# A change to a kernel

A Trainium2 kernel in raw Bass. Each change is traced through the code before it is run; then its result is given, and at the end why.

## The inputs

From the reference program:

~~~python
D_MODEL = 1024
BATCH = 1
SEQ = 256
DEPTH = 2
N_MIXERS = 3
BLOCK = 128
RMS_EPS = 1e-6
SWA_HEADS = 16
SWA_KV_HEADS = 2
SWA_HEAD_DIM = 64
SWA_WINDOW = 128
REL_BUCKETS = 32
REL_MAX_DIST = 128
SB_HEADS = 16
SB_HEAD_DIM = 64
MLA_HEADS = 16
MLA_NOPE_DIM = 64
MLA_ROPE_DIM = 32
MLA_V_DIM = 64
MLA_Q_RANK = 384
MLA_KV_RANK = 256
ROPE_THETA = 10000.0
FFN_DIM = 2816
N_EXPERTS = 8
TOP_K = 2
EXPERT_DIM = 3584
kernel_name = 'hybrid_swa_stickbreak_mla_moe_trunk'
_drawn_inputs = setup_inputs
def setup_inputs(seed: int = 0) -> dict:
    key = jax.random.key(seed)
    ks = jax.random.split(key, 24)
    f32 = jnp.float32
    nA, nB, nC = _n_layers_of(0), _n_layers_of(1), _n_layers_of(2)
    n_dense, n_moe = len(range(0, DEPTH, 2)), len(range(1, DEPTH, 2))
    def w(k, shape, fan_in):
        return jax.random.normal(k, shape, f32) * (fan_in ** -0.5)
    def gain(k, shape):
        return 1.0 + 0.02 * jax.random.normal(k, shape, f32)
    qkv_a = (SWA_HEADS + 2 * SWA_KV_HEADS) * SWA_HEAD_DIM
    mla_down = MLA_Q_RANK + MLA_KV_RANK + MLA_ROPE_DIM
    return {
        'x': jax.random.normal(ks[0], (BATCH, SEQ, D_MODEL), f32),
        'rel_bias': 0.5 * jax.random.normal(ks[1], (REL_BUCKETS, SWA_HEADS), f32),
        'attn_norm': gain(ks[2], (DEPTH, D_MODEL)),
        'ffn_norm': gain(ks[3], (DEPTH, D_MODEL)),
        'final_norm': gain(ks[4], (D_MODEL,)),
        'swa_w_qkv': w(ks[5], (nA, D_MODEL, qkv_a), D_MODEL),
        'swa_b_qkv': 0.02 * jax.random.normal(ks[6], (nA, qkv_a), f32),
        'swa_sinks': 0.5 * jax.random.normal(ks[7], (nA, SWA_HEADS), f32),
        'swa_w_o': w(ks[8], (nA, SWA_HEADS * SWA_HEAD_DIM, D_MODEL), SWA_HEADS * SWA_HEAD_DIM),
        'sb_w_qkv': w(ks[9], (nB, D_MODEL, 3 * SB_HEADS * SB_HEAD_DIM), D_MODEL),
        'sb_w_o': w(ks[10], (nB, SB_HEADS * SB_HEAD_DIM, D_MODEL), SB_HEADS * SB_HEAD_DIM),
        'mla_w_down': w(ks[11], (nC, D_MODEL, mla_down), D_MODEL),
        'mla_q_norm': gain(ks[12], (nC, MLA_Q_RANK)),
        'mla_w_uq': w(ks[13], (nC, MLA_Q_RANK, MLA_HEADS * (MLA_NOPE_DIM + MLA_ROPE_DIM)), MLA_Q_RANK),
        'mla_kv_norm': gain(ks[14], (nC, MLA_KV_RANK)),
        'mla_w_ukv': w(ks[15], (nC, MLA_KV_RANK, MLA_HEADS * (MLA_NOPE_DIM + MLA_V_DIM)), MLA_KV_RANK),
        'mla_w_o': w(ks[16], (nC, MLA_HEADS * MLA_V_DIM, D_MODEL), MLA_HEADS * MLA_V_DIM),
        'ffn_w_gate': w(ks[17], (n_dense, D_MODEL, FFN_DIM), D_MODEL),
        'ffn_w_up': w(ks[18], (n_dense, D_MODEL, FFN_DIM), D_MODEL),
        'ffn_w_down': w(ks[19], (n_dense, FFN_DIM, D_MODEL), FFN_DIM),
        'moe_router': w(ks[20], (n_moe, D_MODEL, N_EXPERTS), D_MODEL),
        'moe_w_gate': w(ks[21], (n_moe, N_EXPERTS, D_MODEL, EXPERT_DIM), D_MODEL),
        'moe_w_up': w(ks[22], (n_moe, N_EXPERTS, D_MODEL, EXPERT_DIM), D_MODEL),
        'moe_w_down': w(ks[23], (n_moe, N_EXPERTS, EXPERT_DIM, D_MODEL), EXPERT_DIM),
    }
def setup_inputs(seed=0):
    import zlib
    import numpy as np
    out = dict(_drawn_inputs(seed))
    spreads = {}
    factors = {'final_norm': 2.872, 'swa_sinks': 5.349}
    for name, (base, spread) in spreads.items():
        noise = np.random.default_rng([zlib.crc32(name.encode()), seed]).standard_normal(out[name].shape)
        drawn = base * np.exp(spread * noise) if base else spread * noise
        out[name] = __import__('jax').numpy.asarray(drawn.astype(out[name].dtype))
    for name, factor in factors.items():
        out[name] = (out[name] * factor).astype(out[name].dtype)
    return out
~~~

## The kernel

This version passes the check below. Parts that the changes do not touch are left out, as marked.

~~~python
from contextlib import ExitStack
import numpy as np
import concourse.bass as bass
from concourse import mybir
F32 = mybir.dt.float32
F32R = mybir.dt.float32r
I32 = mybir.dt.int32
U32 = mybir.dt.uint32
ALU = mybir.AluOpType
ACT = mybir.ActivationFunctionType
AX = mybir.AxisListType
P = 128
SEQ, D = 256, 1024
TB = SEQ // P
DT = D // P
HALF = 512
DH = D // HALF
H, HD = 16, 64
FT = H * HD // P
KV = 2
WINDOW = 128
GROUP = 4
# ... lines 23 to 25 left out
E, EDIM = 8, 3584
BT = HALF // P
QUAD = 32
GROUPS = P // QUAD
CHUNKS = 3
CAP = CHUNKS * QUAD
SPAN = EDIM // GROUPS
BLOCKS = EDIM // P
TURNS = BLOCKS // 2
PART = SPAN // 2
SPAN_TILES = SPAN // P
OUT = D // GROUPS
FILL_ORDER = (0, 1, 8, 9, 2, 3, 4, 5, 6, 7)
SLOTS = len(FILL_ORDER)
AREA_SLOTS = 4
SLOT = EDIM
LOADS = 2 * DT + 2 * GROUPS
LIGHT = (1, 3, 5, 7)
LIGHT_CHUNKS = 2
LIGHT_CAP = LIGHT_CHUNKS * QUAD
HEAVY_BEFORE = E - len(LIGHT)
RANKS = [LIGHT.index(n) + HEAVY_BEFORE if n in LIGHT else n - sum(m < n for m in LIGHT) for n in range(E)]
BEFORE_LOOP = E - 2
PASSES = 1 + -(-(SEQ - LIGHT_CAP) // LIGHT_CAP)
# ... lines 50 to 55 stand in the diff
    return i * light + HEAVY_BEFORE * (heavy - light)
QKV_TILES = (H + 2 * KV) * HD // P
OTHERS = QKV_TILES + 2 * DT
EPS = 1e-6
SCALE = HD ** -0.5
# ... lines 61 to 64 left out
NORM_ORDER = [(tb, dh) for dh in range(DH) for tb in range(TB)]
HALF_T = DT // 2
RAW = 7
SPLIT = 3
FFN_BLOCKS = -(-FFN_TILES // BT)
def block_order(blocks):
    order = []
# ... lines 72 to 76 left out
        kind, b = name[1:]
        return kind != "down" and b < FFN_BLOCKS - 1 and (kind, b) != ("gate", 0)
    return name in (("q1", 1), ("k1", 0), ("k1", 1))
def unit_ends():
    ends, at = [], {}
    def add(name, *keys):
        at[name] = len(ends)
# ... lines 84 to 87 left out
    for kind, b in block_order(FFN_BLOCKS):
# ... lines 89 to 107 left out
    kind = LOAD_ENDS[m]
# ... lines 109 to 111 left out
def parted(i):
    return not isinstance(i, int) or i >= E - 1
# ... lines 114 to 130 left out
C_IDENT, C_TRI, C_BEFORE, C_FLIP, C_IOTA = 0, P, 2 * P, 3 * P, 4 * P
# ... lines 132 to 147 left out
    for tb in range(TB):
# ... lines 149 to 164 left out
class Uses:
    def __init__(self):
        self.at, self.fills, self.frees, self.next = {}, [0] * 8, [0] * 8, 0
    def use(self, key, bank=None, counted=True):
        if bank is None:
            bank = self.next
            self.next = (bank + 1) % 8
        self.at[key] = (bank, self.fills[bank], self.frees[bank])
# ... lines 173 to 188 left out
        for half in range(2):
            u.use(("s1", g, half), banks[half])
        for half in range(2):
            u.use(("s0", g, half), banks[2 + half])
    def swa_transposes(g, banks):
        for t, bank in enumerate(banks):
# ... lines 195 to 205 left out
    for tb, bank in enumerate((4, 5)):
        u.use(("wo0", 0, tb), bank)
    u.use(("oT0", 1), 6)
    for tb, bank in enumerate((2, 7)):
# ... lines 210 to 215 left out
        for j, bank in enumerate(banks):
# ... lines 217 to 220 left out
        for kind in ("gate", "up"):
# ... lines 222 to 228 left out
    for tb in range(TB):
        for dh in range(DH):
# ... lines 231 to 234 left out
    for j, bank in ((2, 6), (3, 2)):
# ... lines 236 to 242 left out
        for half in range(2):
            u.use(("z", b, half), 2 * (b % 2) + half)
    for vh in range(2):
        for tb in range(TB):
# ... lines 247 to 249 left out
    for dh in range(DH):
        for tb in range(TB):
# ... lines 252 to 260 left out
    for kind in ("g", "u"):
# ... lines 262 to 265 left out
    for part in range(2):
# ... lines 267 to 274 left out
USES, FILLS, FREES = plan()
# ... lines 276 to 283 left out
    return (key if isinstance(key, str) else key[0]) in IN_LOOP
class Steps:
    def __init__(self, engine, sem):
        self.engine, self.sem, self.n, self.i, self.each = engine, sem, 0, None, 0
# ... lines 288 to 290 left out
    def settle(self):
        self.engine.wait_ge(self.sem, self.n if self.i is None else self.i * self.each + self.n)
# ... lines 293 to 300 left out
def build(nc, a):
    ctx = ExitStack()
    with ctx:
        def sb(name, shape, dt=F32):
            return ctx.enter_context(nc.sbuf_tensor(name, shape, dt))
# ... lines 306 to 313 left out
        work = free_later[:, TB * D + 4096:TB * D + 4096 + 4608]
# ... lines 315 to 321 left out
        columns = sb("columns", [P, OTHERS])
# ... lines 323 to 330 left out
        w0 = 2 * KV * HD
# ... lines 332 to 353 left out
        order_rank = sb("order_rank", [P, E])
        item_expert = sb("item_expert", [P, E], I32)
        pcol = sb("pcol", [P, TB, 1])
        top = sb("top", [P, TB, E])
# ... lines 358 to 366 stand in the diff
        with nc.sbuf_tensor("split_area", [P, split_size + input_size + 6 * HALF], F32R) as split_area:
            pass
        late_area = sb("late_area", [P, split_size + input_size + 6 * HALF])
        def place_of(area, n):
# ... lines 371 to 374 left out
        inT = split_area[:, split_size:split_size + input_size].rearrange("p (a t s) -> p a t s", a=2, t=DT)
# ... lines 376 to 379 left out
        slots = ([raw_area[:, n * SLOT:(n + 1) * SLOT] for n in range(AREA_SLOTS)]
                 + [late_area[:, n * pitch:n * pitch + SLOT] for n in range(AREA_SLOTS)]
                 + [free_later[:, n * SLOT:(n + 1) * SLOT] for n in range(2)])
        spare = [late_area[:, n * pitch + SLOT:(n + 1) * pitch] for n in range(AREA_SLOTS)]
# ... lines 384 to 389 left out
        before = consts[:, C_BEFORE:C_BEFORE + P]
        flip = consts[:, C_FLIP:C_FLIP + P]
        iota = consts[:, C_IOTA:C_IOTA + SEQ]
# ... lines 393 to 401 left out
        w0 = split_size + input_size
# ... lines 403 to 406 left out
        w0 = (2 * TB + 2) * E * E
# ... lines 408 to 418 left out
        w0 = 3 * P * GROUP
        score = [area.rearrange("p (a k) -> p a k", a=GROUP) for area in
                 (early_h[:, :, :].rearrange("p t d -> p (t d)")[:, 0:w0], work[:, 0:w0], work[:, w0:2 * w0])]
        probs = work[:, 2 * w0:3 * w0]
# ... lines 423 to 428 left out
        soft = [pair(work, 4 + n) for n in range(2)]
        stick = ([pair(early_h[:, :, :].rearrange("p t d -> p (t d)"), n) for n in range(2)] + [pair(work, n) for n in range(4)]
                 + soft)
        fail_high = [pair(hid, 2 * n) for n in range(2)]
        fail_low = [pair(hid, 2 * n + 1) for n in range(2)]
        f_silu = work[:, 0:2 * HALF]
        f_prod = work[:, 2 * HALF:4 * HALF]
        f_gate = work[:, 4 * HALF:6 * HALF]
# ... lines 437 to 451 stand in the diff
        last_rows_full = sem("last_rows_full")
        loads_used = sem("loads_used")
        scattered = sem("scattered")
        hidden_ready = sem("hidden_ready")
        x_added = sem("x_added")
        place_back_ready = sem("place_back_ready")
# ... lines 458 to 522 left out
        def begin(pe, key, i=None):
            b, _, n = USES[key]
            if looped(key):
                pe.wait_ge(psum_free[b], ahead_of(i, FREES[b], LIGHT_FREES[b]) + (n - none_back(b, i)))
            elif n > 0:
                pe.wait_ge(psum_free[b], n)
            return bank[:, b, :]
        def filled(ins, key):
            ins.then_inc(psum_full[USES[key][0]], 1)
        def full(eng, key, i=None):
            b, n, _ = USES[key]
            eng.wait_ge(psum_full[b], ahead_of(i, FILLS[b], LIGHT_FILLS[b]) + (n + 1 - none_back(b, i)) if looped(key) else n + 1)
            return bank[:, b, :]
        def freed(ins, key):
            ins.then_inc(psum_free[USES[key][0]], 1)
        def taken(eng, key, i=None):
            b, _, n = USES[key]
            eng.wait_ge(psum_free[b], ahead_of(i, FREES[b], LIGHT_FREES[b]) + (n + 1 - none_back(b, i)) if looped(key) else n + 1)
# ... lines 541 to 552 left out
        for kind in ("gate", "up"):
            for n in range(2):
                narrow[AT[("ffn", kind, FFN_BLOCKS - 1)] + n] = FFN - (FFN_BLOCKS - 1) * HALF
        def make_high(act, n):
# ... lines 557 to 561 left out
            nc.scalar.copy(high[n % SPLIT][:, :, 0:c], raw[r][:, :, 0:c]).then_inc(high_done, 1)
        def make_high_halves(act, n):
            r, c = n % RAW, narrow.get(n, HALF)
            act.wait_ge(raw_full[r], 16)
            for part, signal in ((0, half_high), (1, high_done)):
                tiles = slice(part * HALF_T // 2, (part + 1) * HALF_T // 2)
                nc.scalar.copy(high[n % SPLIT][:, tiles, 0:c], raw[r][:, tiles, 0:c]).then_inc(signal, 1)
        def make_low_halves(dve, n, halves):
            r, c = n % RAW, narrow.get(n, HALF)
            for part, made, signal in ((0, half_high, half_low), (1, high_done, low_done)):
                dve.wait_ge(made, halves if part == 0 else n + 1)
                tiles = slice(part * HALF_T // 2, (part + 1) * HALF_T // 2)
                nc.vector.tensor_tensor(low[n % SPLIT][:, tiles, 0:c], raw[r][:, tiles, 0:c],
                                        high[n % SPLIT][:, tiles, 0:c].bitcast(F32), ALU.subtract).then_inc(signal, 1)
# ... lines 576 to 580 left out
        def make_low_half(dve, n, part):
            dve.wait_ge(high_done, n + 1)
            tiles = slice(part * HALF_T // 2, (part + 1) * HALF_T // 2)
            ins = nc.vector.tensor_tensor(low[n % SPLIT][:, tiles, :], raw[n % RAW][:, tiles, :],
                                          high[n % SPLIT][:, tiles, :].bitcast(F32), ALU.subtract)
            if part == 1:
# ... lines 587 to 593 left out
        def by_rows(slot):
            return slot[:, :, :].rearrange("p (t c) n -> p t (c n)", c=DH)
        def probabilities(engine, g):
            s = score[g % 3]
            for tb, c0, c1 in ((1, 0, 2 * P), (0, 2 * P, 3 * P)):
                inv = inverse[:, g % 3, tb, :].unsqueeze(2).to_broadcast([P, GROUP, c1 - c0])
# ... lines 600 to 608 stand in the diff
        @block.sync
        def _(sp):
            for tb in range(TB):
                sp.dma_start(x[:, tb, :], a["x"][0, tb * P:(tb + 1) * P, :]).then_inc(x_loaded[tb], 16)
# ... lines 613 to 616 left out
            def row_half(n, w, k, c0, c1):
                r0 = k * HALF_T * P
                load(n, raw[n % RAW][:, :, 0:c1 - c0],
                     w[r0:r0 + HALF_T * P, c0:c1].rearrange("(t p) n -> p t n", p=P))
            def columns(n, w, c0, c1):
                for k in range(2):
                    row_half(n + k, w, k, c0, c1)
# ... lines 624 to 634 left out
            def rows(n, w, r0, r1):
# ... lines 636 to 671 left out
            def expert_loads(e, i):
                for m in range(LOADS):
# ... lines 674 to 685 left out
                    c0 = (m - 2 * DT) * SLOT
                    if m == LOADS - 1 and parted(i):
                        sp.dma_start(slot[:, 0:SLOT - D], w[:, c0:c0 + SLOT - D]).then_inc(arrived, 16)
                        sp.dma_start(slot[:, SLOT - D:SLOT], w[:, c0 + SLOT - D:c0 + SLOT]).then_inc(last_rows_full, 16)
                        continue
                    sp.dma_start(slot, w[:, c0:c0 + SLOT]).then_inc(arrived, 16)
# ... lines 692 to 703 left out
            for tb in range(TB):
                for dh in range(DH):
                    if (tb, dh) == (1, 1):
                        sp.wait_ge(half_scaled, 1)
                    else:
                        sp.wait_ge(h_ready, TB * GROUPS * (len(NORMS) - 1 - LATE) + DH * tb + dh + 1)
                    cols = slice(dh * HALF, (dh + 1) * HALF)
                    sp.dma_start(a["out"][0, tb * P:(tb + 1) * P, cols], h[:, tb, cols]).then_inc(stored, 16)
            sp.wait_ge(stored, 16 * TB * DH)
        @block.gpsimd
        def _(pool):
# ... lines 715 to 726 left out
            pool.dma_start(kv_bias[:, :], a["swa_b_qkv"][0:1, H * HD:].to_broadcast([P, 2 * KV * HD])).then_inc(kv_bias_loaded, 16)
# ... lines 728 to 743 left out
            nc.gpsimd.tensor_tensor(router[:, :, 0:E], router[:, :, 0:E],
                                    gains[3].unsqueeze(2).to_broadcast([P, DT, E]), ALU.mult).then_inc(router_ready, 1)
# ... lines 746 to 752 left out
        def _(act):
            def load_gain(k):
                name, layer = NORMS[k]
                row = a[name].rearrange("(o d) -> o d", o=1) if layer is None else a[name][layer:layer + 1]
                act.dma_start(gain_row[:, :], row.to_broadcast([P, D])).then_inc(gain_loaded, 16)
# ... lines 758 to 809 left out
            def input_part_high(name, j):
                b = full(act, (name, j))
                nc.scalar.copy(inT_high[:, 2 * j:2 * j + 2, :].rearrange("p t s -> p (t s)"), b).then_inc(input_high_ready, 1)
# ... lines 813 to 884 left out
            act.dma_start(final_gain[:, :], a["final_norm"].rearrange("(o d) -> o d", o=1).to_broadcast([P, D])).then_inc(
                final_gain_loaded, 16)
            def ffn_high(b):
                cols = 2 * HALF if b < FFN_BLOCKS - 1 else HALF
# ... lines 889 to 896 left out
                nc.scalar.copy(hidden(b)[0], f_prod[:, 0:cols]).then_inc(f_high_ready, 1)
            for kind, b in block_order(FFN_BLOCKS):
                if kind == "gate" and whole_depth(("ffn", kind, b)):
                    for c in range(2):
                        split_to(AT[("ffn", kind, b)] + c + SPLIT)
                        act.wait_ge(gate_scaled, 2 * (b - 1) + c + 1)
                        cols = slice(c * HALF, (c + 1) * HALF)
                        nc.scalar.activation(f_silu[:, cols], f_gate[:, cols], ACT.Silu).then_inc(silu_done, 1)
                    continue
                split_to(end(("ffn", kind, b)) + (1 if (kind, b) == ("down", FFN_BLOCKS - 1) else SPLIT - 1))
                if kind == "gate":
                    for c in range(2 if b < FFN_BLOCKS - 1 else 1):
                        taken(act, ("fg", b, c))
                        cols = slice(c * HALF, (c + 1) * HALF)
                        nc.scalar.activation(f_silu[:, cols], f_gate[:, cols], ACT.Silu).then_inc(silu_done, 1)
# ... lines 912 to 957 left out
            def routed_part(j):
                b = full(act, ("xT", j))
                freed(nc.scalar.copy(routed[:, 2 * j:2 * j + 2, :].rearrange("p t s -> p (t s)"), b), ("xT", j))
            norm(3, added("wo1"), lambda: (routed_part(1), routed_part(3)))
            nc.scalar.preload_act_table(ACT.Exp)
            act.wait_ge(gap_ready, 1)
# ... lines 964 to 982 stand in the diff
                item(n)
            act.wait_ge(items_ready, 1)
            items = act.value_load(n_items[0:1, 0:1], min_val=E, max_val=PASSES * E)
            with act.Fori(E - 1, items) as i:
# ... lines 987 to 989 left out
            for tb in range(TB):
                for dh in range(DH):
                    act.wait_ge(x_added, tb * DH + dh + 1)
# ... lines 993 to 996 left out
            nc.scalar.mul(h[:, 1, HALF:D], x_gained[1], rstd[:, k, 1:2]).then_inc(half_scaled, 1)
        @block.vector
        def _(dve):
# ... lines 1000 to 1006 left out
            def add_to_x(key, tb, dh, i=None, scale=None):
                b = full(dve, key, i)
                part = x[:, tb, dh * HALF:(dh + 1) * HALF]
# ... lines 1010 to 1018 left out
            def norm(k, name=None, unit=None):
                def sum_of_halves(tb, sums):
                    dve.wait_ge(sumsq_ready, sums)
                    V.tensor_tensor(total_sq[:, tb:tb + 1], sumsq[:, tb, 0:1], sumsq[:, tb, 1:2],
                                    ALU.add).then_inc(total_sq_ready, 1)
# ... lines 1024 to 1029 left out
                def scaled(tb, quarters=range(GROUPS)):
                    for q in quarters:
                        rows, gain = [v.rearrange("p (t q f) -> p q t f", q=GROUPS, f=QUAD)[:, q, :, :]
# ... lines 1033 to 1059 left out
            def input_part_low(name, j):
                inputs[0] += 1
                dve.wait_ge(input_high_ready, inputs[0])
                part = slice(2 * j, 2 * j + 2)
# ... lines 1064 to 1074 left out
            def row_scales(k, unit=None):
                dve.wait_ge(sumsq_ready, TB * DH * (k + 1))
                V.tensor_tensor(total_sq[:, :], sumsq[:, :, 0], sumsq[:, :, 1], ALU.add).then_inc(total_sq_ready, TB)
# ... lines 1078 to 1090 left out
            def late_norm(k, name, unit, early, scales=(None, None)):
                def add(dh, tb):
# ... lines 1093 to 1141 left out
            freed(V.tensor_copy(columns[:, :], b[:, 0:OTHERS]), "columns")
# ... lines 1143 to 1230 left out
            for kind, b in block_order(FFN_BLOCKS):
                if whole_depth(("ffn", kind, b)):
                    for c in range(2):
# ... lines 1234 to 1239 left out
                        else:
# ... lines 1241 to 1244 left out
                            V.tensor_tensor(f_prod[:, cols], f_silu[:, cols], f_up[:, cols], ALU.mult).then_inc(prod_ready, 1)
# ... lines 1246 to 1257 left out
                if kind == "up":
                    for c in range(2 if b < FFN_BLOCKS - 1 else 1):
# ... lines 1260 to 1263 left out
                        cols = slice(c * HALF, (c + 1) * HALF)
# ... lines 1265 to 1291 left out
            def clamp(b):
# ... lines 1293 to 1296 left out
                V.tensor_scalar(soft[b % 2], bank[:, lo:lo + 2, 0:3 * P], SOFT_TOP, None, ALU.min).then_inc(clamped_ready, 1)
            def soft_plus(b):
                lo = 2 * (b % 2)
                dve.wait_ge(soft_ready, b + 1)
                V.tensor_tensor(soft[b % 2], bank[:, lo:lo + 2, 0:3 * P], soft[b % 2], ALU.max).then_inc(fail_ready, 1)
# ... lines 1302 to 1372 left out
            V.tensor_tensor(R[6], R[1], R[4], ALU.add).then_inc(picks_ready, 1)
# ... lines 1374 to 1381 left out
            def at_pass(n):
                return slice(n % E, n % E + 1) if isinstance(n, int) else bass.ds(n & (E - 1), 1)
            def choose(e):
                steps.mark(V.tensor_copy(pcol[:, :, :], posm[:, :, e]))
                steps.settle()
                for tb in range(TB):
                    ins = V.tensor_scalar(place[:, tb, :], iota[:, 1:CAP + 1], pcol[:, tb, :], None, ALU.is_equal)
# ... lines 1389 to 1391 left out
            def choose_weights(e):
                weights_of(comb[:, :, e])
            def slots_spread():
                steps.settle()
# ... lines 1396 to 1417 stand in the diff
                here = posm[:, :, at_pass(i)]
                steps.mark(V.tensor_scalar(here, here, -float(chunks(i) * QUAD), None, ALU.add))
                choose(at_pass(i + 1))
                choose_weights(at_pass(i + 1))
                p = full(dve, "next", i)
# ... lines 1423 to 1443 stand in the diff
                                     order_key[:, :].unsqueeze(2).to_broadcast([P, E, E]), ALU.is_gt))
                link(V.tensor_reduce(order_rank[:, :], item_at[:, :, :], axis=AX.X, op=ALU.add))
                link(V.tensor_tensor(item_at[:, :, :], order_rank[:, :].unsqueeze(1).to_broadcast([P, E, E]),
                                     rank_row.unsqueeze(2).to_broadcast([P, E, E]), ALU.is_equal))
                rows = [P, 2 * TB + 2, E, E]
                link(V.tensor_tensor(item_parts[:, :, :, :], by_expert[:, :, :].unsqueeze(2).to_broadcast(rows),
                                     item_at[:, :, :].unsqueeze(1).to_broadcast(rows), ALU.mult))
                link(V.tensor_reduce(by_item[:, :, :], item_parts[:, :, :, :], axis=AX.X, op=ALU.add))
# ... lines 1452 to 1457 left out
                link(V.tensor_reduce(crowd[:, PASSES + 1:PASSES + 2], crowd[:, 1:PASSES + 1], axis=AX.X, op=ALU.add))
                V.tensor_copy(n_items[:, 0:1], crowd[:, PASSES + 1:PASSES + 2])
                V.tensor_scalar(n_items[:, 1:2], crowd[:, PASSES + 1:PASSES + 2], -float(BEFORE_LOOP), None,
                                ALU.add).then_inc(items_ready, 1)
# ... lines 1462 to 1470 left out
            link(V.tensor_tensor(first_comb, R[7], R[8], ALU.add))
            weights_of(first_comb[:, :, 0:1])
            b = full(dve, ("first gather", 1))
            freed(V.tensor_copy(gathered[1], b[:, 0:4 * CAP].rearrange("p (t s) -> p t s", t=4)), ("first gather", 1))
            b = full(dve, "first slots")
            freed(V.tensor_copy(next_slots[0:CAP, :], b[0:CAP, 0:3]), "first slots")
            taken(dve, "first slots")
# ... lines 1478 to 1481 left out
            dve.wait_ge(items_ready, 1)
            items = dve.value_load(n_items[0:1, 0:1], min_val=E, max_val=PASSES * E)
            with dve.Fori(E - 1, items) as i:
                steps.loop(i, E - 1, 7)
# ... lines 1486 to 1492 stand in the diff
                V.tensor_tensor(total_sq[:, tb:tb + 1], sumsq[:, tb, 0:1], sumsq[:, tb, 1:2],
                                ALU.add).then_inc(total_sq_ready, 1)
            def root_inverse(tb):
                dve.wait_ge(root_ready, TB * k + tb + 1)
                V.reciprocal(rstd[:, k, tb:tb + 1], root[:, tb:tb + 1]).then_inc(rstd_ready, 1)
            def half_scaled_here(tb, dh):
                cols = slice(dh * HALF, (dh + 1) * HALF)
                V.scalar_tensor_tensor(h[:, tb, cols], x[:, tb, cols], rstd[:, k, tb:tb + 1], final_gain[:, cols],
# ... lines 1501 to 1510 left out
            dve.wait_ge(x_added, TB * DH)
# ... lines 1512 to 1515 left out
            V.tensor_tensor(x_gained[1], x[:, 1, HALF:D], final_gain[:, HALF:D], ALU.mult).then_inc(half_gained, 1)
# ... lines 1517 to 1520 left out
        def _(pe):
            def mm(out, lhsT, rhs, start, stop, **kw):
                return nc.tensor.matmul(out, lhsT, rhs, start=start, stop=stop, **kw)
# ... lines 1524 to 1573 left out
            def tokens(tb):
                return slice(tb * P, (tb + 1) * P)
# ... lines 1576 to 1593 left out
            def by_features(keys, n0, between=None, middle=None):
                for k in range(2):
                    w = unit(n0 + k)
                    for j, key in enumerate(keys):
                        b = begin(pe, key) if k == 0 else bank[:, USES[key][0], :]
                        for s in range(2):
                            for t in range(HALF_T):
                                cols = slice((2 * j + s) * P, (2 * j + s + 1) * P)
# ... lines 1602 to 1611 left out
            def by_features_deep(keys, n0, middle=None, between=None):
                for c in range(2):
                    w = unit(n0 + c)
                    wh, wl = by_tiles(w[0]), by_tiles(w[1])
                    for s in range(2):
# ... lines 1617 to 1619 left out
                        for t in range(DT):
                            inputs(t, every)
                            cols = slice(s * P, (s + 1) * P)
# ... lines 1623 to 1647 left out
                filled(nc.tensor.transpose(b[:, 0:OTHERS], other_rows, ident[0:OTHERS, 0:OTHERS]), "columns")
# ... lines 1649 to 1813 left out
            def sb_scores(n):
# ... lines 1815 to 1823 left out
                for half in range(2):
                    diagonal = z[half].rearrange("p (k s) -> p k s", k=TB)[:, :, 0:P]
                    ins = mm(diagonal, mask_scale[:, :], mask_tri[:, :].unsqueeze(1).to_broadcast([P, TB, P]), False, False,
                             skip_group_check=True)
# ... lines 1828 to 1844 left out
            def sb_sums(n):
                pe.wait_ge(fail_high_ready, n + 1)
                pe.wait_ge(fail_low_ready, n + 1)
                for half in range(2):
                    b = bank[:, USES[("z", n, half)][0], :]
                    parts = (fail_high[n % 2][:, half, :], fail_low[n % 2][:, half, :])
# ... lines 1851 to 1912 left out
            for t in range(DT):
# ... lines 1914 to 1916 left out
                ins = mm(b[j * QUAD:(j + 1) * QUAD, 0:SEQ], router[:, t, :], routed[:, t, :], t < 4, t >= 4,
                         skip_group_check=True)
# ... lines 1919 to 1921 left out
            for tb in range(TB):
                ins = mm(b[:, tb * E:(tb + 1) * E], quad_logits[:, tokens(tb)], fold, tb == 0, tb == TB - 1,
                         skip_group_check=True)
# ... lines 1925 to 1932 left out
            def quad(j):
                return slice(j * QUAD, (j + 1) * QUAD)
            def gather(name, cap, i=None):
                outs = [begin(pe, (name, part), i) for part in range(2)]
                for tb in range(TB):
                    if i is None:
                        pe.wait_ge(h_ready, GROUPS * (tb + 1))
                    for part in range(2):
                        for n in range(HALF_T):
                            for q in range(GROUPS):
                                c0 = q * OUT + (part * HALF_T + n) * QUAD
# ... lines 1944 to 1947 left out
            def slot_sums(key, i=None):
                b = begin(pe, key, i)
                for tb in range(TB):
                    for c in range(CHUNKS):
                        ins = mm(b[quad(c), 0:3], place[:, tb, quad(c)], token[:, tb, :], tb == 0, tb == TB - 1,
                                 skip_group_check=True)
# ... lines 1954 to 1958 left out
            def load_done(ins, m):
                if m not in LOAD_ENDS:
                    ins.then_inc(loads_used, 1)
            def gate_or_up(kind, m0, i, k):
                def part(b, t, w):
                    key = (kind, b)
                    out = begin(pe, key, i) if t == 0 else bank[:, USES[key][0], :]
                    w = w.rearrange("p (j f r) -> p j f r", j=GROUPS, f=QUAD)
                    for j in range(GROUPS):
                        ins = mm(out[quad(j), 0:PART].rearrange("p (f r) -> p f r", f=QUAD), gathered[t // HALF_T][:, t % HALF_T, quad(b // 2)],
                                 w[:, j, :, b % 2 * TURNS:(b % 2 + 1) * TURNS], t == 0, t == DT - 1,
                                 skip_group_check=True)
# ... lines 1971 to 2028 stand in the diff
                        gather("gather", chunks(i + 1) * QUAD, i)
                    if j == 1 and begun:
                        results_back(i)
            def item(i, first=False, k=None):
                if first:
                    taken(pe, ("first gather", 0))
                else:
                    for part in range(2):
                        taken(pe, ("gather", part), i - 1)
                gate_or_up("g", 0, i, k)
                pe.wait_ge(place_ready, i + 2)
                pe.wait_ge(weights_ready, i + 2)
                slot_sums("next", i)
                gate_or_up("u", DT, i, k)
# ... lines 2043 to 2059 stand in the diff
            gather("first gather", CAP)
            pe.wait_ge(weights_ready, 1)
            slot_sums("first slots")
            for n in range(E - 1):
# ... lines 2064 to 2085 left out
~~~

## The check

Each version is built for the chip and then run in the instruction-level simulator with its race detector on. The run must end, and the outputs must be finite and agree with the reference within bounds. A version can fail by a data race, a semaphore race, a deadlock, NaN or inf, wrong values, a read of memory that it has not written, or a refusal by the build. The simulator fills memory that was never written with NaN and refuses most reads of bytes that still belong to an earlier tile.

## Change 1, to the kernel above

~~~diff
--- before.py
+++ after.py
@@ -50,6 +50,8 @@
 assert LIGHT[-1] == E - 1
 def chunks(i):
     return CHUNKS if isinstance(i, int) and i % E not in LIGHT else LIGHT_CHUNKS
+def parts_order(i):
+    return [b for half in range(2) for b in range(half, 2 * chunks(i), 2)]
 def ahead_of(i, heavy, light):
     if isinstance(i, int):
         return sum(light if e in LIGHT else heavy for e in range(i))
@@ -358,9 +360,9 @@
         top_at = sb("top_at", [P, TB, E], U32)
         token = sb("token", [P, TB, 3])
         next_slots = sb("next_slots", [P, 3])
-        next_sum = sb("next_sum", [P, CHUNKS, 3])
-        slot_sum = sb("slot_sum", [P, CHUNKS, 3])
-        slot_token = sb("slot_token", [P, CHUNKS])
+        next_sum = sb("next_sum", [P, CHUNKS + 1, 3])
+        slot_sum = sb("slot_sum", [P, CHUNKS + 1, 3])
+        slot_token = sb("slot_token", [P, CHUNKS + 1])
         n_items = sb("n_items", [P, 2], I32)
         split_size = 2 * SPLIT * unit_size
         input_size = 2 * DT * SEQ
@@ -437,15 +439,16 @@
         f_up = work[:, 6 * HALF:8 * HALF]
         head_sums = [work[:, n * HALF:(n + 1) * HALF] for n in range(2)]
         w0 = 2 * SLOT - TB * D - 4096
-        act_up = work[:, w0:w0 + CHUNKS * SPAN].rearrange("p (c f) -> p c f", c=CHUNKS)
+        act_up = work[:, w0:w0 + CHUNKS * SPAN]
         w0 += CHUNKS * SPAN
-        y_sb = work[:, w0:w0 + CHUNKS * OUT].rearrange("p (c n) -> p c n", c=CHUNKS)
-        place_back = [spare[c // 2][:, c % 2 * SEQ:(c % 2 + 1) * SEQ] for c in range(CHUNKS)]
+        y_joint = work[:, w0:w0 + HALF]
+        y_third = work[:, w0 + HALF:w0 + HALF + OUT]
+        back_joint, back_third = spare[0][:, 0:SEQ], spare[0][:, SEQ:2 * SEQ]
         place = spare[1][:, SEQ:SEQ + TB * CAP].rearrange("p (t s) -> p t s", t=TB)
         gathered = [spare[2 + part][:, 0:HALF_T * CAP].rearrange("p (t s) -> p t s", t=HALF_T) for part in range(2)]
         x_gained = [kv_area[:, n * HALF:(n + 1) * HALF] for n in range(TB)]
         w0 = split_size + input_size
-        hidden_turned = late_area[:, w0:w0 + CHUNKS * SPAN].rearrange("p (c f) -> p c f", c=CHUNKS)
+        hidden_turned = late_area[:, w0:w0 + CHUNKS * SPAN]
         bank = ctx.enter_context(nc.psum_tensor("bank", [P, 8, HALF], F32))
         bias_dram = nc.dram_tensor("bias_dram", [H, 2 * WINDOW], F32)
         load_full = [sem(f"load_full{n}") for n in range(SLOTS)]
@@ -600,9 +603,15 @@
                 ins = engine.tensor_tensor(s[:, :, c0:c1], s[:, :, c0:c1], inv, ALU.mult)
             ins.then_inc(probs_ready[g], 1)
         def swiglu_part(b):
-            return act_up[:, b // 2, b % 2 * PART:(b % 2 + 1) * PART]
-        def by_rows_of_down(v):
-            return v.rearrange("p (r f) -> p r f", f=QUAD)
+            if b < 2 * LIGHT_CHUNKS:
+                joint = act_up[:, b % 2 * SPAN:(b % 2 + 1) * SPAN]
+                return joint.rearrange("p (r c f) -> p r c f", c=LIGHT_CHUNKS, f=QUAD)[:, :, b // 2, :]
+            third = act_up[:, LIGHT_CHUNKS * SPAN + b % 2 * PART:LIGHT_CHUNKS * SPAN + (b % 2 + 1) * PART]
+            return third.rearrange("p (r f) -> p r f", f=QUAD)
+        def turned_by(b):
+            if b < 2 * LIGHT_CHUNKS:
+                return slice(b % 2 * SPAN, (b % 2 + 1) * SPAN)
+            return slice(LIGHT_CHUNKS * SPAN + b % 2 * PART, LIGHT_CHUNKS * SPAN + (b % 2 + 1) * PART)
         def from_bank(p):
             return p[:, 0:PART].rearrange("p (f r) -> p r f", f=QUAD)
         block = ctx.enter_context(nc.Block())
@@ -964,19 +973,19 @@
             nc.scalar.activation(picks[:, 5, :], picks[:, 4, :], ACT.Exp).then_inc(gap_exp, 1)
             nc.scalar.preload_act_table(ACT.Silu)
             def item(i):
-                for b in range(2 * chunks(i)):
+                for b in parts_order(i):
                     p = full(act, ("g", b), i)
-                    freed(nc.scalar.activation(by_rows_of_down(swiglu_part(b)), from_bank(p), ACT.Silu), ("g", b))
+                    freed(nc.scalar.activation(swiglu_part(b), from_bank(p), ACT.Silu), ("g", b))
                 cap = chunks(i + 1) * QUAD
                 for part in range(2):
                     p = full(act, ("gather", part), i)
                     freed(nc.scalar.copy(gathered[part][:, :, 0:cap], p[:, 0:HALF_T * cap].rearrange("p (t s) -> p t s", t=HALF_T)),
                           ("gather", part))
                 p = full(act, ("y", 0), i)
-                freed(nc.scalar.copy(y_sb[:, 0:2, :], p.rearrange("p (c n) -> p c n", c=2)), ("y", 0))
+                freed(nc.scalar.copy(y_joint, p), ("y", 0))
                 if chunks(i) == CHUNKS:
                     p = full(act, ("y", 1), i)
-                    freed(nc.scalar.copy(y_sb[:, 2, :], p[:, 0:OUT]), ("y", 1))
+                    freed(nc.scalar.copy(y_third, p[:, 0:OUT]), ("y", 1))
             b = full(act, ("first gather", 0))
             freed(nc.scalar.copy(gathered[0], b[:, 0:4 * CAP].rearrange("p (t s) -> p t s", t=4)), ("first gather", 0))
             for n in range(E - 1):
@@ -1396,22 +1405,26 @@
                 for j in range(GROUPS):
                     for c in range(CHUNKS):
                         ins = V.tensor_copy(next_sum[j * QUAD:(j + 1) * QUAD, c, :], next_slots[c * QUAD:(c + 1) * QUAD, :])
+                for a in range(2):
+                    ins = V.tensor_copy(next_sum[a * HD:(a + 1) * HD, CHUNKS, :], next_slots[0:HD, :])
                 link(ins)
-            def rows_placed(parts):
+            def rows_placed(third):
                 link(V.tensor_scalar(slot_token[:, :], slot_sum[:, :, 2], -float(SEQ), float(SEQ), ALU.mult, ALU.add))
                 link(V.tensor_tensor(slot_token[:, :], slot_token[:, :], slot_sum[:, :, 0], ALU.add))
-                for c in parts:
-                    ins = V.tensor_scalar(place_back[c], iota, slot_token[:, c:c + 1], None, ALU.is_equal)
-                ins.then_inc(place_back_ready, 1)
+                if third:
+                    V.tensor_scalar(back_third, iota, slot_token[:, CHUNKS - 1:CHUNKS], None, ALU.is_equal)
+                V.tensor_scalar(back_joint, iota, slot_token[:, CHUNKS:CHUNKS + 1], None,
+                                ALU.is_equal).then_inc(place_back_ready, 1)
             def results_added(i):
-                for q in range(GROUPS):
-                    p = full(dve, ("back", q), i).rearrange("p (t n) -> p t n", t=TB)
-                    part = x[:, :, q * OUT:(q + 1) * OUT]
-                    freed(V.tensor_tensor(part, part, p, ALU.add), ("back", q))
+                for tb in range(TB):
+                    for dh in range(DH):
+                        p = full(dve, ("back", tb * DH + dh), i)
+                        part = x[:, tb, dh * HALF:(dh + 1) * HALF]
+                        freed(V.tensor_tensor(part, part, p, ALU.add), ("back", tb * DH + dh))
             def item(i, first=False):
                 if not first:
                     full(dve, ("gather", 1), i - 1)
-                    rows_placed(range(chunks(i - 1) if isinstance(i, int) else CHUNKS))
+                    rows_placed(not isinstance(i, int) or chunks(i - 1) == CHUNKS)
                 link(V.tensor_copy(slot_sum[:, :, :], next_sum[:, :, :]))
                 if chunks(i) < CHUNKS:
                     link(V.memset(slot_sum[:, chunks(i):CHUNKS, 2:3], 0.0))
@@ -1423,21 +1436,23 @@
                 freed(V.tensor_copy(next_slots[0:CAP, :], p[0:CAP, 0:3]), "next")
                 taken(dve, "next", i)
                 slots_spread()
-                for b in range(2 * chunks(i)):
+                for b in parts_order(i):
                     p = full(dve, ("u", b), i)
                     taken(dve, ("g", b), i)
                     weight = slot_sum[:, b // 2, 1:2]
-                    hidden_part = by_rows_of_down(swiglu_part(b))
+                    hidden_part = swiglu_part(b)
                     freed(V.scalar_tensor_tensor(hidden_part, from_bank(p), weight, hidden_part, ALU.mult, ALU.mult), ("u", b))
+                    if b < LIGHT_CHUNKS:
+                        continue
+                    if b < 2 * LIGHT_CHUNKS:
+                        taken(dve, ("u", b - LIGHT_CHUNKS), i)
                     taken(dve, ("u", b), i)
-                    V.transpose(hidden_turned[:, b // 2, b % 2 * PART:(b % 2 + 1) * PART],
-                                swiglu_part(b)).then_inc(hidden_ready, 1)
+                    V.transpose(hidden_turned[:, turned_by(b)], act_up[:, turned_by(b)]).then_inc(hidden_ready, 1)
                 if not first:
                     results_added(i)
             def row_added(tb, dh):
-                first = tb * GROUPS + 2 * dh
-                part = x[:, tb, dh * HALF:(dh + 1) * HALF].rearrange("p (q n) -> p q n", q=2)
-                V.tensor_tensor(part, part, bank[:, first:first + 2, 0:OUT], ALU.add).then_inc(x_added, 1)
+                part = x[:, tb, dh * HALF:(dh + 1) * HALF]
+                V.tensor_tensor(part, part, bank[:, tb * DH + dh, :], ALU.add).then_inc(x_added, 1)
             def items_ordered():
                 link(V.scalar_tensor_tensor(order_key[:, :], by_expert[:, 2 * TB, :], float(E), tie, ALU.mult, ALU.subtract))
                 link(V.tensor_tensor(item_at[:, :, :], order_key[:, :].unsqueeze(1).to_broadcast([P, E, E]),
@@ -1486,7 +1501,7 @@
                 item(i)
                 steps.end()
             steps.after(items - 1)
-            rows_placed(range(LIGHT_CHUNKS))
+            rows_placed(False)
             k = len(NORMS) - 1
             def sums_added(tb):
                 dve.wait_ge(sumsq_ready, len(NORM_ORDER) * k + DH * (tb + 1))
@@ -1971,58 +1986,73 @@
                     if t == DT - 1:
                         filled(ins, key)
                     return ins
-                joint, parts = DT if kind == "g" else DT - 2, 2 * chunks(i)
+                joint, parts = DT if kind == "g" else DT - 2, parts_order(i)
                 for t in range(joint):
                     w = load(m0 + t, i, k)
-                    for b in range(parts):
+                    for b in parts:
                         ins = part(b, t, w)
                     load_done(ins, m0 + t)
                 last = [(t, load(m0 + t, i, k)) for t in range(joint, DT)]
-                for b in range(parts):
+                for b in parts:
                     for t, w in last:
                         ins = part(b, t, w)
-                        if b == parts - 1:
+                        if b == parts[-1]:
                             load_done(ins, m0 + t)
             def results_back(i):
                 pe.wait_ge(place_back_ready, i)
                 taken(pe, ("y", 0), i - 1)
                 if not isinstance(i, int) or chunks(i - 1) == CHUNKS:
                     taken(pe, ("y", 1), i - 1 if isinstance(i, int) else E - 2)
-                parts = chunks(i - 1) if isinstance(i, int) else CHUNKS
-                outs = [begin(pe, ("back", q), i) for q in range(GROUPS)]
+                third = not isinstance(i, int) or chunks(i - 1) == CHUNKS
+                outs = [begin(pe, ("back", n), i) for n in range(TB * DH)]
                 for tb in range(TB):
-                    for c in range(parts):
-                        for q in range(GROUPS):
-                            ins = mm(outs[q][:, tb * OUT:(tb + 1) * OUT], place_back[c][quad(q), tokens(tb)],
-                                     y_sb[quad(q), c, :], (tb, c) == (0, 0), c == parts - 1, skip_group_check=True)
-                            if (tb, c) == (TB - 1, parts - 1):
-                                filled(ins, ("back", q))
+                    for dh in range(DH):
+                        rows = slice(dh * HD, (dh + 1) * HD)
+                        ins = mm(outs[tb * DH + dh], back_joint[rows, tokens(tb)], y_joint[rows, :], True, not third,
+                                 skip_group_check=True)
+                        if not third:
+                            filled(ins, ("back", tb * DH + dh))
+                for tb in range(TB if third else 0):
+                    for q in range(GROUPS):
+                        n, c0 = tb * DH + q // 2, q % 2 * OUT
+                        ins = mm(outs[n][:, c0:c0 + OUT], back_third[quad(q), tokens(tb)], y_third[quad(q), :], False,
+                                 q % 2 == 1, skip_group_check=True)
+                        if q % 2 == 1:
+                            filled(ins, ("back", n))
             def expert_down(i, begun, k):
+                third = chunks(i) == CHUNKS
+                ready = ahead_of(i, 4, 2)
+                y = begin(pe, ("y", 0), i)
+                y_three = begin(pe, ("y", 1), i) if third else None
                 for j in range(GROUPS):
                     m = 2 * DT + 2 * j
                     w = [load(m, i, k), None]
-                    order = [(s, c) for s in range(SPAN_TILES) for c in range(chunks(i))]
+                    order = [(s, joint) for s in range(SPAN_TILES) for joint in ((True, False) if third else (True,))]
                     if j == GROUPS - 1 and not parted(i):
-                        order.sort(key=lambda sc: (min(sc[0], SPAN_TILES // 2 + 1), sc[1] * (sc[0] > SPAN_TILES // 2)))
-                    for s, c in order:
+                        order.sort(key=lambda sc: (min(sc[0], SPAN_TILES // 2 + 1), (not sc[1]) * (sc[0] > SPAN_TILES // 2)))
+                    for s, joint in order:
                         if s == SPAN_TILES // 2 and w[1] is None:
                             w[1] = load(m + 1, i, k)
                         n = j * SPAN_TILES + s
-                        if n == BLOCKS - 1 and c == 0 and parted(i):
+                        if n == BLOCKS - 1 and parted(i):
                             pe.wait_ge(last_rows_full, k * 16)
-                        if n % (BLOCKS // 2) == 0:
-                            pe.wait_ge(hidden_ready, ahead_of(i, 2 * CHUNKS, 2 * LIGHT_CHUNKS) + (2 * c + n // (BLOCKS // 2) + 1))
+                        if n % TURNS == 0:
+                            pe.wait_ge(hidden_ready, ready + n // TURNS * (2 if third else 1) + (1 if joint else 2))
                         first, final = (j, s) == (0, 0), (j, s) == (GROUPS - 1, SPAN_TILES - 1)
-                        key = ("y", c // 2)
-                        out = begin(pe, key, i) if first and c != 1 else bank[:, USES[key][0], :]
-                        cols = slice(c % 2 * OUT, (c % 2 + 1) * OUT)
-                        for q in range(GROUPS):
-                            part, c0 = divmod(s * D + q * OUT, SLOT)
-                            ins = mm(out[quad(q), cols], hidden_turned[:, c, n * QUAD:(n + 1) * QUAD], w[part][:, c0:c0 + OUT],
-                                     first and c != 1, final, skip_group_check=True)
-                        if final and c > 0:
-                            filled(ins, key)
-                        if s == SPAN_TILES // 2 and c == chunks(i) - 1:
+                        if joint:
+                            for dh in range(DH):
+                                part, c0 = divmod(s * D + dh * HALF, SLOT)
+                                ins = mm(y[dh * HD:(dh + 1) * HD, :], hidden_turned[:, n * HD:(n + 1) * HD],
+                                         w[part][:, c0:c0 + HALF], first, final, skip_group_check=True)
+                        else:
+                            for q in range(GROUPS):
+                                part, c0 = divmod(s * D + q * OUT, SLOT)
+                                c1 = LIGHT_CHUNKS * SPAN + n * QUAD
+                                ins = mm(y_three[quad(q), 0:OUT], hidden_turned[:, c1:c1 + QUAD],
+                                         w[part][:, c0:c0 + OUT], first, final, skip_group_check=True)
+                        if final:
+                            filled(ins, ("y", 0 if joint else 1))
+                        if s == SPAN_TILES // 2 and joint != third:
                             load_done(ins, m)
                     load_done(ins, m + 1)
                     if j == 0:
@@ -2043,17 +2073,14 @@
                 expert_down(i, not first, k)
             def last_scattered(i):
                 pe.wait_ge(place_back_ready, i + 1)
-                for b in range(2 * CHUNKS):
-                    taken(pe, ("u", b), i if b < 2 * LIGHT_CHUNKS else E - 2)
-                for q in range(GROUPS):
-                    taken(pe, ("back", q), i)
+                for n in range(TB * DH):
+                    taken(pe, ("back", n), i)
                 taken(pe, ("y", 0), i)
-                taken(pe, "next", i)
                 for tb in range(TB):
-                    for c in range(LIGHT_CHUNKS):
-                        for q in range(GROUPS):
-                            ins = mm(bank[:, tb * GROUPS + q, 0:OUT], place_back[c][quad(q), tokens(tb)],
-                                     y_sb[quad(q), c, :], c == 0, c == LIGHT_CHUNKS - 1, skip_group_check=True)
+                    for dh in range(DH):
+                        rows = slice(dh * HD, (dh + 1) * HD)
+                        ins = mm(bank[:, tb * DH + dh, :], back_joint[rows, tokens(tb)], y_joint[rows, :], True, True,
+                                 skip_group_check=True)
                     ins.then_inc(scattered, 1)
             keep_clock(("first gather", 1), 1)
             pe.wait_ge(place_ready, 1)
~~~

### Trace

1. The hunks, in order.
   - `parts_order(i)` is new: heavy gives 0,2,4,1,3,5 and light gives 0,2,1,3.
   - `next_sum`, `slot_sum` and `slot_token` gain a fourth entry.
   - `act_up` and `hidden_turned` become flat. `y_sb` becomes `y_joint` and `y_third`. `place_back` becomes `back_joint` and `back_third`.
   - `swiglu_part` returns a strided view, and `turned_by` is new.
   - ACT `item`: new part order and two copies of y.
   - DVE: `slots_spread`, `rows_placed`, `results_added`, the transposes and `row_added`.
   - The closing call is `rows_placed(False)`.
   - PE: `gate_or_up` order, `results_back`, `expert_down`, and `last_scattered` with fewer waits and banks 0 to 3.

2. Extents. `SPAN` = 896, `PART` = 448, `TURNS` = 14. `act_up` and `hidden_turned` keep 2688 columns. `y_joint` 512 + `y_third` 256 = 768 = the old 3*256. `spare[0]` holds 0:256 and 256:512, both used before, and `place` stays in `spare[1][:, SEQ:]`. The three small tensors grow by 28 bytes per partition together.

3. Does the joint layout survive the transpose? For b=2, half 0, the view is `(r c f)` with r=14, c=2, f=32, taken at c=1: [P,14,32], matching `from_bank` [P,14,32]. VectorE transposes 32×32 blocks, so block r*2+c lands at columns half*896 + r*64 + c*32. PE reads `n*HD:(n+1)*HD` with n = half*14+r: n=15 gives 960 = 896+64, equal. Its 64 columns are slots 0..63 in order. The third chunk starts at 1792; n=14 reads 2240 = 1792+448, which is `turned_by(5)`. The layouts agree.

4. Does each transpose see both halves written? For b=0 and b=1, `if b < LIGHT_CHUNKS: continue`. For b=2, `taken(dve, ("u", 0), i)` and `taken(dve, ("u", 2), i)` wait for both multiplies; b=3 waits for 1 and 3. Parts 4 and 5 wait for themselves. The ACT writes were awaited through `taken(dve, ("g", b), i)`.

5. `hidden_ready`. Heavy increments: b=2 →1, 4 →2, 3 →3, 5 →4. PE waits at n=0: 1 joint, 2 third; at n=14: 3 and 4. Light increments 2, with waits 1 and 2. The bases: `ahead_of(7,4,2)` = 4*4+3*2 = 22, and the symbolic form gives 7*2 + 4*2 = 22. Iteration 8 starts at 24. The counts fit exactly.

6. Could the new part order break bank counts? `plan()` is left out. All parts of one kind accumulate together from t=0 to DT-1, so they must already sit in distinct banks; permuting them inside one kind leaves each bank's sequence across kinds unchanged. ACT and DVE use the same permutation, and ACT's g loop needs nothing from u. The final `load_done` uses `parts[-1]`, the last part issued.

7. Down projection. For dh=0,1 the columns `s*D + dh*HALF` never straddle 3584: s=3, dh=0 gives 3072..3584 in part 0; s=3, dh=1 gives part 1, column 0. `w[1]` is loaded on first reaching s=3. `joint != third` releases the first slot after the third's s=3 when heavy, after joint when light. The sorted order keeps s=3 joint before third. For s=6 the part-1 column is 2560 = `SLOT - D`, guarded by `last_rows_full`.

8. PSUM of y. Outputs are partitions 0:64 and 64:128 of one bank, both with start on the first trip; the Trainium skill's PSUM page says clearing is per bank and written quadrant, so neither clears the other. `filled` follows dh=1, and the skill's TensorE page says matmuls complete in program order. Both y banks are now begun before the first load; their earlier users finish on ACT and DVE without needing this item's y, so no cycle shows.

9. Placement. `next_sum[a*64:(a+1)*64, 3, :]` receives `next_slots[0:64]` for both a, before `link(ins)`. `slot_sum` copies all four entries, and the light memset touches entry 2 only. Thus `back_joint` partition a*64+slot carries that slot's token, matching `y_joint`. With entry 2 zeroed, the token is 256 or more, outside iota 0..255, so a stale finite `y_third` contributes zero in later loop trips. At i=7 the preceding item 6 is heavy; symbolic i keeps third true, so its rows are added.

10. Scatter groups. Joint: start over a whole 512-column bank, K=64. Third: start False in columns 0:256 or 256:512, adding onto bits joint set. Without third, each joint matmul fills; with it, q=1 and q=3 fill banks n = 0..3 once. Hence one fill per key either way, and `results_added` reads the same tb and dh.

11. A question on concurrency: q=0 and q=1 of the third chunk use row tiles at partitions 0 and 32 and both write bank `("back", 2*tb)`; previously each q had its own bank. The skill's PSUM page warns that different row tiles into one bank and quadrant may collide on silicon. On TensorE's queue they are in program order and their columns are disjoint. No printed line shows the simulator's detector treating two TensorE writes as unordered. This stays a risk.

12. Reuse. DVE rewrites `back_joint` in item i only after `results_added(i-1)` saw every back bank full, so PE has read it. ACT rewrites `y_joint` only after y(i) is full, and PE issues the matmul that fills it after `results_back(i)`. ACT's next silu follows g(i+1), after PE waited for all transposes. These close.

13. `last_scattered` drops the waits on u and next. PE had already waited for every `hidden_ready`, which DVE raises after the u reads and after `taken(dve, "next", i)`. Heavy parts 4 and 5 finished in item 6 the same way. Banks 0..3 are also covered for back and y(0), whose ACT copy follows the gather copies. `row_added` reads bank tb*DH+dh in full, 512 columns. The lines around the `scattered` wait are left out, but the semaphore still rises once per tb.

14. `Steps`: the printed links per item are not altered in number, since the added copies are unlinked before the same final `link(ins)`; the loop constant 7 still holds.

15. Weighing: indices, counts and reuse close. The riskiest new access is the pair of third-chunk row tiles in one bank, closed in the simulated run by TensorE's issue order and disjoint columns; if the detector models row-tile collisions, the failure would be a bank conflict. The forecast is a pass.

Verdict before the run: it passes the check (chance of passing: 73 in 100).

### Result

The version failed with a data race.

~~~text
PsumBankConflict: PSUM bank conflict (core 0): PE WRITE(bank) and the earlier PE WRITE(bank) both use PSUM bank 0, partitions 0-31, and nothing orders them: the earlier instruction is PE instruction #3240 and engine PE is only synchronized with PE instructions through #3221. PSUM collision: two Tensor Engine matmuls from different row tiles (stationary operands at SBUF partitions 0 and 32, tiling mode 32x128) write the same PSUM bank quadrant (partitions 0-127 and 0-127) without ordering. The PE array runs different row tiles of one tiling mode concurrently; on trn2 this is NRT error 1004 (PSUM_COLLISION) at 4 or more fp32 columns per matmul and silently wrong sums at 1-2 columns.
Prior Instruction I-7089 :  PE Matmult out=[dt.float32@bank_set:[[4096, 128], [1, 256]]] in=[dt.float32@free_later_set+10368:[[10752, 32], [1, 256]], dt.float32@late_area_set+3840:[[19456, 32], [1, 128]]] start_tensor_calc=False stop_tensor_calc=False tile_size=(32, 128) tile_position=(0, 0) 
Current Instruction I-7090 :  PE Matmult out=[dt.float32@bank_set+256:[[4096, 128], [1, 256]]] in=[dt.float32@free_later_set+354432:[[10752, 32], [1, 256]], dt.float32@late_area_set+626432:[[19456, 32], [1, 128]]] start_tensor_calc=False stop_tensor_calc=True tile_size=(32, 128) tile_position=(32, 0)  update:S[psum_full0]++1
~~~

## Trying a fix

Step 11 found this pair: the message's I-7089 and I-7090 are q=0 and q=1 of `back_third`, row tiles 0 and 32, in bank 0. Queue order was wrongly accepted there. A repair needs one 32-row tile per bank: bank q, with tb choosing 256 columns.

~~~diff
--- before.py
+++ after.py
@@ -1417,9 +1417,8 @@
                                 ALU.is_equal).then_inc(place_back_ready, 1)
             def results_added(i):
-                for tb in range(TB):
-                    for dh in range(DH):
-                        p = full(dve, ("back", tb * DH + dh), i)
-                        part = x[:, tb, dh * HALF:(dh + 1) * HALF]
-                        freed(V.tensor_tensor(part, part, p, ALU.add), ("back", tb * DH + dh))
+                for q in range(GROUPS):
+                    p = full(dve, ("back", q), i).rearrange("p (t n) -> p t n", t=TB)
+                    part = x[:, :, q * OUT:(q + 1) * OUT]
+                    freed(V.tensor_tensor(part, part, p, ALU.add), ("back", q))
             def item(i, first=False):
                 if not first:
@@ -2005,19 +2004,18 @@
                     taken(pe, ("y", 1), i - 1 if isinstance(i, int) else E - 2)
                 third = not isinstance(i, int) or chunks(i - 1) == CHUNKS
-                outs = [begin(pe, ("back", n), i) for n in range(TB * DH)]
+                outs = [begin(pe, ("back", q), i) for q in range(GROUPS)]
                 for tb in range(TB):
-                    for dh in range(DH):
-                        rows = slice(dh * HD, (dh + 1) * HD)
-                        ins = mm(outs[tb * DH + dh], back_joint[rows, tokens(tb)], y_joint[rows, :], True, not third,
-                                 skip_group_check=True)
-                        if not third:
-                            filled(ins, ("back", tb * DH + dh))
+                    for q in range(GROUPS):
+                        rows = slice(q // 2 * HD, (q // 2 + 1) * HD)
+                        ins = mm(outs[q][:, tb * OUT:(tb + 1) * OUT], back_joint[rows, tokens(tb)],
+                                 y_joint[rows, q % 2 * OUT:(q % 2 + 1) * OUT], tb == 0, not third, skip_group_check=True)
+                        if tb == TB - 1 and not third:
+                            filled(ins, ("back", q))
                 for tb in range(TB if third else 0):
                     for q in range(GROUPS):
-                        n, c0 = tb * DH + q // 2, q % 2 * OUT
-                        ins = mm(outs[n][:, c0:c0 + OUT], back_third[quad(q), tokens(tb)], y_third[quad(q), :], False,
-                                 q % 2 == 1, skip_group_check=True)
-                        if q % 2 == 1:
-                            filled(ins, ("back", n))
+                        ins = mm(outs[q][:, tb * OUT:(tb + 1) * OUT], back_third[quad(q), tokens(tb)], y_third[quad(q), :],
+                                 False, True, skip_group_check=True)
+                        if tb == TB - 1:
+                            filled(ins, ("back", q))
             def expert_down(i, begun, k):
                 third = chunks(i) == CHUNKS
~~~

In `results_back`, bank q now receives 32-row matmuls only from row tile q, and joint matmuls only from row tile q//2 of the 64-row mode. Only tb=0 starts, so tb=1 overwrites clear bits and the third chunk adds. Each key still fills and frees once. The open risk is joint row tile 0 or 64 followed by third row tile 32 or 96 of another mode in one bank, besides faults in later items that the early stop hid. Chance of passing: 76 in 100.

The patched version passed the check.

The run confirms that giving each 32-row tile its own bank removes the reported conflict, and that bits, fills and `results_added` agree; the patched version was not run on a chip. The pairs named as the open risk are still there, in banks 1 and 3, and the check accepted them: they are of different tiling modes, and the message speaks of row tiles of one mode. It cures the fault. It gives up the 512-column joint matmuls and half-row adds inside `results_back` and `results_added`, but keeps K=64. "A repair needs one 32-row tile per bank" is too narrow: a semaphore wait between q=0 and q=1, and between q=2 and q=3, would also order them.

## Why change 1 failed

The deciding rule stands in the message and on the Trainium skill's PSUM page: different row tiles of one tiling mode may not write one bank and quadrant at the same time, and software must order them. Disjoint columns do not help. Before the change `outs[q][:, tb * OUT:(tb + 1) * OUT]` kept each q, and so each row tile, in a bank of its own.

A chip would be harmed: the page gives error 1004 at four or more fp32 columns, and these have 256.

The trace in hindsight. Step 11 found the exact pair, banks and rule, then set them aside: "they are in program order and their columns are disjoint". The PSUM page denies both defences: it leaves synchronization of row tiles to software, and it bounds a collision by bank and quadrant rather than by address. Step 15 repeated the error by saying that issue order closes the access.

Step 10 is right on accumulation bits and fill counts; the change of row tile inside one bank came up only in step 11.

The trace named no second fault, and the patched version's run showed none.

To carry over. When matmuls with a contraction below 128 are moved to share a PSUM bank, list the start partition and the tile size of each one's operands per bank and quadrant: two different row tiles of one tiling mode there need a wait or an explicit drain between them, and neither disjoint columns nor TensorE program order replaces it.
